# A change to a kernel

A Trainium2 kernel in raw Bass. Each change is traced through the code before it is run; then its result is given, and at the end why.

## The inputs

From the reference program:

~~~python
D_MODEL = 1024
BATCH = 1
SEQ = 1024
DEPTH = 2
SSM_HEADS = 16
SSM_HEAD_DIM = 64
SSM_INNER = SSM_HEADS * SSM_HEAD_DIM
SSM_GROUPS = 2
SSM_STATE = 128
SSM_CONV = 5
SSM_CHUNK = 128
SSM_XBC = SSM_INNER + 2 * SSM_GROUPS * SSM_STATE
POOL_WIDTH = D_MODEL
POOL_WINDOWS = (2, 4, 8, 16)
POOL_GROUP = POOL_WIDTH // len(POOL_WINDOWS)
EVEN_IN = SSM_INNER + SSM_XBC + 2 * SSM_HEADS + POOL_WIDTH
EVEN_MIX = SSM_INNER + POOL_WIDTH
ATT_HEADS = 8
ATT_HEAD_DIM = 64
ATT_BLOCK = 128
REL_BUCKETS = 32
REL_MAX_DIST = 128
FF = 2816
FF_CONV = 3
EPS = 1e-6
N_EVEN = (DEPTH + 1) // 2
N_ODD = DEPTH // 2
kernel_name = 'hybrid_ssd_pool_diffattn_encoder'
~~~

The reference program's inputs, by name, type and shape:

~~~text
x: float32 [1, 1024, 1024]
c: float32 [1, 1024]
norm_g: float32 [2, 4, 1024]
w_ada: float32 [2, 1024, 6144]
b_ada: float32 [2, 6144]
e_w_in: float32 [1, 1024, 3616]
e_conv_w: float32 [1, 5, 1536]
e_conv_b: float32 [1, 1536]
e_dt_bias: float32 [1, 2, 16]
e_a_log: float32 [1, 2, 16]
e_d_skip: float32 [1, 16]
e_ssm_norm: float32 [1, 1024]
e_pool_w: float32 [1, 4, 256, 256]
e_pool_scale: float32 [1, 1024]
e_w_out: float32 [1, 2048, 1024]
o_w_qkv: float32 [1, 1024, 3072]
o_lam_q1: float32 [1, 64]
o_lam_k1: float32 [1, 64]
o_lam_q2: float32 [1, 64]
o_lam_k2: float32 [1, 64]
o_subln: float32 [1, 128]
o_w_o: float32 [1, 1024, 1024]
rel_table: float32 [32, 8]
f_w_up: float32 [2, 1024, 5632]
f_conv_w: float32 [2, 3, 2816]
f_conv_b: float32 [2, 2816]
f_w_down: float32 [2, 2816, 1024]
~~~

## The kernel

This version passes the check below. Parts that the changes do not touch are left out, as marked.

~~~python
from contextlib import ExitStack
import numpy as np
import concourse.bass as bass
from concourse import mybir
P = 128
SEQ = 1024
D = 1024
KT = D // P
CH = SEQ // P
HALF = 512
SSM_HEADS, SSM_HEAD_DIM, SSM_GROUPS, SSM_STATE = 16, 64, 2, 128
HPG = SSM_HEADS // SSM_GROUPS
# ... lines 13 to 25 left out
P_BADA, P_C, P_SSMN, P_PSC, P_SUBLN = 0, 96, 104, 112, 120
P_NG, P_CW = 0, 64
P_FCW, P_FCB, P_CB = 0, 66, 110
U_DT, U_U, U_XS, U_Z = 0, 1, 9, 21
U_OUTB, U_OUTA = 29, 37
U_FFN0, U_ATT, U_WO, U_FFN1 = 45, 111, 135, 143
U_END = 209
ADA_START, ADA_XS, ADA_Z, ADA_END = 8, 24, 34, 48
ADA_PE, ADA_POOL, ADA_DVE = (0, 1, 4), (2, 6), (3, 5, 7)
ADA_IN_XS = (1, 1, 1, 1, 1, 0, 1, 1, 1, 1, 1, 0)
def build(nc, io, out):
    ctx = ExitStack()
    with ctx:
        base = (nc.sbuf_base + 31) // 32 * 32
        KB = 1024
        def at(name, kb, shape, dt=F32):
            return nc.alloc_sbuf_tensor_at(name, shape, dt, offset=base + int(kb * KB))
        def sem(name):
            return ctx.enter_context(nc.semaphore(name))
# ... lines 45 to 51 left out
        AR = 120
# ... lines 53 to 61 left out
        xbc = at("xbc_T", AR, [P, 12, SEQ])
        ada_w = at("ada_w", AR + 48, [P, 2, 8, 256])
        ada_w0 = at("ada_w_first", 32, [P, ADA_START // 2, 8, 512])
        CPW = 1028
        cp = at("conv_in", AR + 64, [P, 2, CPW])
# ... lines 67 to 75 left out
        MS = AR + 82
        ident = at("ident", MS, [P, P])
        ones = at("ones", MS + 0.5, [P, P])
# ... lines 79 to 87 left out
        ada_r = [at("ada_part0", AR + 80.25, [P, 256]), at("ada_part1", MS + 4.25, [P, 256])]
        nlam = at("neg_lam", MS + 3.9375, [P, 8])
        NR = ADA_END - ADA_START
# ... lines 91 to 95 left out
        pG = ctx.enter_context(nc.psum_tensor("psum_gemm", [P, 2, 1024], F32))
        pM = ctx.enter_context(nc.psum_tensor("psum_misc", [P, 2, 1024], F32))
        def scratch(name, shape):
            return nc.dram_tensor(name, shape, F32, kind="Internal").ap()
        z_dram = scratch("z_scratch", [KT, P, SEQ])
# ... lines 101 to 108 left out
        s_xsp = sem("x_moved")
        X_OUT, X_BACK = 32, 48
        s_loaded = [sem("w_loaded0"), sem("w_loaded1")]
        s_hi, s_lo, s_used = sem("w_hi_done"), sem("w_lo_done"), sem("w_used")
# ... lines 113 to 122 left out
        s_adaL, s_mods = [sem("ada_loaded0"), sem("ada_loaded1")], sem("mods_done")
        s_adaP, s_adaV, s_apc, s_avc = (sem("ada_batch_pool"), sem("ada_batch_dve"), sem("ada_step_pool"),
                                        sem("ada_step_dve"))
        s_red = sem("ada_part_summed")
# ... lines 127 to 136 left out
        s_evin = [sem("inproj_evacuated0"), sem("inproj_evacuated1")]
        s_win, s_edge, s_pg = sem("window_sums"), sem("edges_done"), sem("pool_g_done")
        s_ypm, s_ype = sem("yp_product"), sem("yp_evacuated")
        s_yps = [sem("yp_saved0"), sem("yp_saved1")]
        s_dts = sem("dt_saved")
        s_cch, s_conv, s_silu = sem("conv_step"), sem("conv_done"), sem("silu_done")
        s_zs = [sem("z_saved0"), sem("z_saved1")]
# ... lines 144 to 177 left out
        def barrier(eng, who):
            phases[who] = phases.get(who, 0) + 1
            eng.drain().then_inc(s_phase, 1)
            eng.wait_ge(s_phase, 4 * phases[who])
# ... lines 182 to 274 left out
        def residual(who, eng, e, g, a=None, u=None):
# ... lines 276 to 312 left out
        def norm(who, eng, e, src, a, b, between=None, after_first=None):
# ... lines 314 to 457 left out
        def sp_program(sp):
# ... lines 459 to 496 left out
            for u in range(0, U_OUTB):
# ... lines 498 to 503 left out
                if U_XS <= u + 1 < U_Z and not ADA_IN_XS[u + 1 - U_XS]:
                    q = (u + 1 - U_XS) // 6 * 4
                    sp.dma_start(x_dram[q:q + 4].rearrange("k p s -> p k s"), X[:, q:q + 4]).then_inc(s_xsp, 16)
            stream_rest(sp)
        def stream_rest(sp):
# ... lines 509 to 516 left out
            for v in range(3 * ATT_HEADS):
                if v == 2:
                    load_first(sp, 4, U_ATT, [unit_src(wq, 0, 8, c * P, P) for c in (8, 0)])
                if v == 4:
                    sp.wait_ge(s_resV, res_v(4, KT - 1))
                    sp.dma_start(x_dram.rearrange("k p s -> p k s"), X[:]).then_inc(s_xsp, 16)
                h, j = v // 3, v % 3
                load_unit(sp, U_ATT + v, 0, unit_src(wq, 0, 8, (h + 8 * (1, 0, 2)[j]) * P, P))
            for j in range(8):
                if j == 4:
                    sp.wait_ge(s_xsp, X_BACK + 16)
                    sp.wait_ge(s_ol, 2 * KT)
                    sp.dma_start(X[:], x_dram.rearrange("k p s -> p k s")).then_inc(s_xsp, 16)
# ... lines 530 to 556 left out
        def setup_pool(pool):
            pool.memset(ident[:], 0.0).then_inc(s_ident, 1)
            pool.memset(ones[:], 1.0).then_inc(s_ident, 1)
# ... lines 560 to 564 left out
            pool.memset(pick[:, NR - 1:NR], 1.0).then_inc(s_ident, 1)
# ... lines 566 to 574 left out
        def setup_pe(pe):
# ... lines 576 to 581 left out
            pe.matmul(pG[:, 0, 0:2], ones[0:64, :], lamv[0:64, 4:6], start=True, stop=True).then_inc(s_f, 1)
# ... lines 583 to 602 left out
        def setup_act(act):
            act.wait_ge(s_parC, 4)
            act.activation(cs_c[:], par[:, 0, P_C:P_C + 8], ACT.Silu).then_inc(s_cs, 1)
            act.wait_ge(s_f, 1)
            act.activation(nlam[:, 1:3], pG[:, 0, 0:2], ACT.Exp).then_inc(s_lexp, 1)
# ... lines 608 to 633 left out
        def ada_direct_pe(pe, b):
# ... lines 635 to 639 left out
            last.then_inc(s_red, 1)
# ... lines 641 to 649 left out
        def first_mods_dve(dve):
# ... lines 651 to 654 left out
            dve.wait_ge(s_red, ADA_START)
            dve.wait_ge(s_parC, 4)
            dve.tensor_tensor(mods[:, 0:16], pM[:, 1, 512:528], par[:, 0, 0:16], ALU.add).then_inc(s_mods, 1)
            dve.wait_ge(s_mods, 1)
            scale_coef(dve, 0, 0)
            dve.wait_ge(s_small, 1)
        def scale_coef(dve, layer, half):
            m = mods[:, layer * 48 + half * 24 + 8:layer * 48 + half * 24 + 16]
            g = par[:, 1, P_NG + layer * 32 + half * 16:P_NG + layer * 32 + half * 16 + 8]
            dve.scalar_tensor_tensor(coef[:, layer * 4 + half * 2], m, 1.0, g, ALU.add, ALU.mult).then_inc(s_small, 1)
# ... lines 665 to 668 left out
        def ev_in_wait(pe, q, i=0):
            if q >= 2:
                pe.wait_ge(s_evin[q % 2], q // 2 + i)
        def inproj_pe(pe):
            def unit(u, hook=None):
                pe.wait_ge(s_lo, u + 1)
                ev_in_wait(pe, u)
                gemm_tile(pe, u, pG[:, u % 2], rh=Hh, rl=Hl, k_wait=hook).then_inc(s_used, 1)
            def pool_product(n):
                pe.wait_ge(s_pg, 2 * (n + 1))
                g = 3 - n
                for m in range(2):
                    for n in range(2):
                        q = 4 * (3 - g) + 2 * m + n
                        if q >= 3:
                            pe.wait_ge(s_ype, q - 2)
# ... lines 685 to 689 left out
            def hook_of(u):
                def hook(k):
                    if k == 4:
                        for b in ada_of(u - 2)[0 if U_XS <= u - 2 < U_Z else 1:]:
                            ada_pe(pe, b)
                    if k == 5 and u == U_XS:
                        pool_product(3)
# ... lines 697 to 702 stand in the diff
            for u in range(1, U_XS):
                unit(u, hook=hook_of(u))
                if u == 3:
                    pe.wait_ge(s_pconst, 32)
                if u >= 3 and u % 2 == 1:
                    pool_product((u - 3) // 2)
            for u in range(U_XS, U_OUTB):
                unit(u, hook=hook_of(u))
            for b in ada_of(U_OUTB - 2)[1:]:
                ada_pe(pe, b)
        def inproj_act(act):
            act.wait_ge(s_used, 1)
            act.activation(dt_row[96:128, :], pG[96:128, 0, :], ACT.Copy).then_inc(s_evin[0], 1)
            split_hi(act, 2)
            def yp_evac(q):
# ... lines 718 to 722 left out
                act.activation(t[:, m, n * HALF:(n + 1) * HALF],
                               pM[:, (q % 3) // 2, (q % 3) % 2 * HALF:(q % 3) % 2 * HALF + HALF], ACT.Copy,
                               scale=par[:, 0, P_PSC + 2 * g + m:P_PSC + 2 * g + m + 1]).then_inc(s_ype, 1)
            act.wait_ge(s_init, 4)
            for j in range(8):
                u = U_U + j
                act.wait_ge(s_used, u + 1)
# ... lines 730 to 732 left out
                act.activation(up[:, j % 2, 8:8 + SEQ], pG[:, u % 2], ACT.Copy).then_inc(s_evin[u % 2], 1)
# ... lines 734 to 738 left out
            def silu(j):
# ... lines 740 to 742 left out
                act.activation(xbc[:, j], ca[:, j % 2], ACT.Silu).then_inc(s_silu, 1)
            for j in range(12):
                u, s = U_XS + j, j % 2
                act.wait_ge(s_used, u + 1)
                split_hi(act, u + 2)
                act.activation(cp[:, s, 2:2 + SEQ], pG[:, u % 2], ACT.Copy).then_inc(s_evin[u % 2], 1)
                act.wait_ge(s_evin[u % 2], u // 2 + 1)
                if j >= 2:
                    act.wait_ge(s_silu, j - 1)
                else:
                    act.wait_ge(s_yps[s], 48)
                act.activation(ca[:, s], cp[:, s, 0:SEQ], ACT.Identity, bias=par[:, 2, P_CB + j:P_CB + j + 1],
                               scale=par[:, 1, P_CW + j:P_CW + j + 1]).then_inc(s_tap, 1)
                if j:
                    silu(j - 1)
# ... lines 758 to 770 stand in the diff
                dve.memset(up[:, s, 8 + SEQ:UPW], 0.0).then_inc(s_init, 1)
                dve.memset(cp[:, s, 0:2], 0.0).then_inc(s_init, 1)
                dve.memset(cp[:, s, 2 + SEQ:CPW], 0.0).then_inc(s_init, 1)
            dve.wait_ge(s_init, 8)
# ... lines 775 to 778 left out
            for j in range(8):
# ... lines 780 to 793 left out
                dve.scalar_tensor_tensor(pg[:, s], w[:, s, 8:8 + SEQ], 1.0 / POOL_WINDOWS[g],
                                         up[:, s, 8:8 + SEQ], ALU.mult, ALU.subtract).then_inc(s_pg, 1)
                for b in ada_of(u)[1 if j >= 4 else 2:]:
                    ada_dve(dve, b)
            for j in range(12):
# ... lines 799 to 801 left out
                for k in range(1, 5):
                    if k > 1:
                        dve.wait_ge(s_cch, 3 * j + k - 1)
                    dve.scalar_tensor_tensor(ca[:, s], cp[:, s, k:k + SEQ], par[:, 1, P_CW + k * 12 + j:P_CW + k * 12 + j + 1],
                                             ca[:, s], ALU.mult, ALU.add).then_inc(s_cch if k < 4 else s_conv, 1)
# ... lines 807 to 817 stand in the diff
            pool.dma_start(dt_dram, dt_row[96:128, :]).then_inc(s_dts, 16)
            adds = 0
            for j in range(8):
                u, s, g = U_U + j, j % 2, 3 - j // 2
                pool.wait_ge(s_evin[u % 2], u // 2 + 1)
                if j >= 2:
                    pool.wait_ge(s_pg, j - 1)
                for lv, (src, dst, off, lo, hi) in enumerate(((up, ta, None, 1, 1040), (ta, tb, 1, 2, 1039),
# ... lines 826 to 830 left out
                    pool.tensor_tensor(dst[:, s, lo:hi], src[:, s, l:l + n], src[:, s, r:r + n], ALU.add
                                       ).then_inc(s_win, 1)
                    adds += 1
                if u >= 3 and u % 2 == 1:
                    yp_save(pool, (u - 3) // 2)
            yp_save(pool, 3)
# ... lines 837 to 843 stand in the diff
            pool.wait_ge(s_dts, 48)
        def yp_save(pool, n):
            for m in range(2):
                pool.wait_ge(s_ype, 4 * n + 2 * m + 2)
# ... lines 848 to 850 left out
        def load_tiles(pool, dst, dram, n=KT):
            for part, (k0, k1) in enumerate(((0, LOAD_A), (LOAD_A, n))):
                pool.dma_start(dst[:, k0:k1], dram[k0:k1].rearrange("k p s -> p k s")).then_inc(s_ypl[part], 16)
# ... lines 854 to 856 left out
        def mods_pe(pe):
            pe.wait_ge(s_mods, 2)
            for m in range(2):
                mm = pe.transpose(pM[:, 1, m * NR:(m + 1) * NR], ada_r[1][0:NR, m * P:(m + 1) * P], ident[0:NR, 0:NR])
            mm.then_inc(s_red, 1)
        def mods_dve(dve):
            dve.wait_ge(s_red, ADA_END + 1)
            for m in range(2):
                dve.tensor_tensor(mods[:, 16:96].rearrange("p (r m) -> p r m", m=2)[:, :, m], pM[:, 1, m * NR:(m + 1) * NR],
                                  par[:, 0, 16:96].rearrange("p (r m) -> p r m", m=2)[:, :, m], ALU.add).then_inc(s_mods, 1)
            dve.wait_ge(s_mods, 4)
            for l in range(2):
                for h in range(2):
                    if (l, h) != (0, 0):
                        scale_coef(dve, l, h)
                    gate_coef(dve, l, h)
            def shift(n):
                o = SHIFTS[n][0] * 48 + SHIFTS[n][1] * 8
                return mods[:, o:o + 8]
            for n in range(len(SHIFTS)):
                dve.tensor_copy(bhl[:, n, :, 0], shift(n)).then_inc(s_small, 1)
            dve.wait_ge(s_small, 8 + len(SHIFTS))
            for n in range(len(SHIFTS)):
                dve.tensor_tensor(bhl[:, n, :, 1], shift(n), bhl[:, n, :, 0].bitcast(F32), ALU.subtract).then_inc(s_small, 1)
        xS = at("x_S", 0, [P, CH, 1024])
        yS = at("y_S", AR, [P, CH, 1024])
        BS = at("B_S", AR + 48, [P, CH, 256])
        Gm = at("G_scores", AR + 56, [P, 2, SEQ])
        tri = at("tri", AR + 64, [P, 2, P])
# ... lines 886 to 888 left out
        T2 = at("cs_rows", AR + 68, [64, SEQ], F32R)
        csb = at("exp_bias", AR + 72, [P, CH, 32])
        dtT = at("dt_T", AR + 73, [32, SEQ])
        sel = at("sel", AR + 77, [64, 32])
        selR = at("sel_r", AR + 77.25, [64, 32], F32R)
        dskip = at("d_skip", AR + 77.5, [P, 16])
        dtb = at("dt_bias", AR + 77.625, [P, 32])
# ... lines 896 to 910 stand in the diff
        tmp = at("off_tmp", AR + 56, [P, 2, 1024])
        st = at("state", AR + 68, [P, 2, 1024])
        yp_in = at("yp_in", 64, [P, KT, SEQ])
        zT = at("z_T", 0, [P, KT, SEQ])
        acc_o = at("acc_out", AR + 64, [P, SEQ])
        s_sdl, s_sc = sem("ssd_loaded"), sem("ssd_consts")
        s_xst, s_xsc = [sem("xs_T0"), sem("xs_T1")], [sem("xs_copied0"), sem("xs_copied1")]
        s_bt, s_bc = sem("B_transposed"), sem("B_copied")
        s_sp, s_spe, s_cs2, s_csc = (sem("softplus_steps"), sem("softplus_exp"),
                                                  sem("cumsum_done"), sem("cumsum_copied"))
        s_ex, s_T2h, s_T2l = (sem("decays_exp"), sem("cs_rows_hi"),
# ... lines 922 to 925 left out
        s_xw, s_Sp, s_st, s_off, s_tmp, s_yacc = ([sem("xw0"), sem("xw1")], [sem("S0"), sem("S1")],
                                                  [sem("st0"), sem("st1")], [sem("off0"), sem("off1")],
                                                  [sem("offtmp0"), sem("offtmp1")], sem("y_accumulated"))
        s_std2 = [sem("st_decayed0"), sem("st_decayed1")]
# ... lines 930 to 941 stand in the diff
            pool.wait_ge(s_sc, 3)
            for d in range(2):
                pool.affine_select(out=tri[:, d], in_=tri[:, d], compare_op=ALU.is_ge, fill=0.0, base=-d,
                                   pattern=[[1, P]], channel_multiplier=-1).then_inc(s_sc, 1)
            for d, sg in ((0, 1), (1, -1)):
                pool.affine_select(out=mask[:, d], in_=mask[:, d], compare_op=ALU.is_ge, fill=MASKED, base=0,
                                   pattern=[[sg, P]], channel_multiplier=-sg).then_inc(s_sc, 1)
            n = 7
            for half in range(2):
                for d in range(2):
                    pool.wait_ge(s_sc, n)
                    pool.affine_select(out=sel[:, 16 * d:16 * d + 16], in_=sel[:, 16 * d:16 * d + 16],
                                       compare_op=ALU.not_equal, fill=1.0 - 2.0 * d, base=-16 * d - 32 * half,
                                       pattern=[[-1, 16]], channel_multiplier=1).then_inc(s_sc, 1)
                    n += 1
            pool.wait_ge(s_sc, n)
            pool.tensor_copy(maskR[:], mask[:]).then_inc(s_sc, 1)
# ... lines 959 to 1035 stand in the diff
            then(dve.tensor_tensor(z, e, z2, ALU.mult))
            then(dve.tensor_tensor(z2, z, z, ALU.mult))
            then(dve.tensor_scalar(p, z2, 1.0 / 15, None, ALU.mult))
            for k in (13, 11, 9, 7, 5, 3):
                then(dve.scalar_tensor_tensor(p, p, 1.0 / k, z2, ALU.add, ALU.mult))
            then(dve.scalar_tensor_tensor(p, p, 1.0, z, ALU.add, ALU.mult))
            then(dve.tensor_scalar(r, v, 0.0, None, ALU.max))
            then(dve.scalar_tensor_tensor(dtS[:].rearrange("p c h -> p (c h)"), p, 2.0, r, ALU.mult, ALU.add))
# ... lines 1044 to 1091 stand in the diff
                    for n in range(2):
# ... lines 1093 to 1105 stand in the diff
                    act.wait_ge(s_dif[d], h + 1)
                    for c in range(CH):
                        last = act.activation(E_[:, h % 2, d, c * P:(c + 1) * P], pG[:, d, c * P:(c + 1) * P], ACT.Exp,
# ... lines 1109 to 1114 stand in the diff
            pool.dma_start(skew_dram, skew).then_inc(s_fs, 16)
        def diag_dve(dve):
            def evac(h):
                dve.wait_ge(s_y, h + 1)
# ... lines 1119 to 1130 stand in the diff
            for h in range(SSM_HEADS - 4, SSM_HEADS):
                evac(h)
        def heads_of(t, c, d):
            return t[:, c, 16 * d:16 * d + 16].rearrange("p (h o) -> p h o", o=1).to_broadcast([P, 16, 64])
# ... lines 1135 to 1138 left out
        def off_pe(pe):
            def outb_half(j, part):
                u = U_OUTB + j
                if part == 0:
# ... lines 1143 to 1146 left out
                mm = gemm_tile(pe, u, outb_ps(j), rh=Hh, rl=Hl, ks=range(4 * part, 4 * part + 4), k_wait=kw)
                if part == 1:
                    mm.then_inc(s_used, 1)
# ... lines 1150 to 1173 left out
        def off_act(act):
            for k in range(KT):
                if k in (0, LOAD_A):
                    act.wait_ge(s_ypl[k > 0], 16)
                act.activation(Hh[:, k], yp_in[:, k], ACT.Copy).then_inc(s_oh, 1)
            for j in range(8):
                act.wait_ge(s_used, U_OUTB + j + 1)
# ... lines 1181 to 1183 left out
                act.activation(acc_o[:], outb_ps(j), ACT.Copy).then_inc(s_evb, 1)
        def off_pool(pool):
            n = [0]
            def acc(t, d):
# ... lines 1188 to 1191 left out
                pool.tensor_tensor(yS[:, c], yS[:, c], tmp[:, d], ALU.add).then_inc(s_yacc, 1)
# ... lines 1193 to 1215 left out
        def off_dve(dve):
            def yp_lo(k):
                dve.wait_ge(s_oh, k + 1)
                dve.tensor_tensor(Hl[:, k], yp_in[:, k], Hh[:, k].bitcast(F32), ALU.subtract).then_inc(s_ol, 1)
            for t in range(CH):
                for d in range(2):
# ... lines 1222 to 1233 left out
                    if 1 <= t < CH - 1:
# ... lines 1235 to 1239 left out
                        dve.tensor_tensor(st[:, d], st[:, d], pG[:, 0], ALU.add).then_inc(s_st[d], 1)
# ... lines 1241 to 1250 left out
        def outa_pe(pe):
# ... lines 1252 to 1262 left out
            def unit(j, ks):
                mm = gemm_tile(pe, U_OUTA + j, outa_ps(j), rh=Hh, rl=Hl, ks=ks)
                if ks[-1] == KT - 1:
                    mm.then_inc(s_used, 1)
# ... lines 1267 to 1291 left out
        def outa_act(act):
            act.wait_ge(s_used, U_OUTA)
            for k in range(KT):
                act.wait_ge(s_yz, k + 1)
                act.activation(Hh[:, k], O[:, k], ACT.Copy, scale=ssm_norm(k)).then_inc(s_nh, 1)
# ... lines 1297 to 1300 left out
            act.dma_start(X[:], x_dram.rearrange("k p s -> p k s")).then_inc(s_xsp, 16)
            split_hi(act, U_OUTA + 3)
            act.wait_ge(s_R, 2)
            act.activation(row_f[:], pM[:, 1], ACT.Copy).then_inc(s_rowc, 1)
            def ready(j):
                act.wait_ge(s_used, U_OUTA + j + 1)
# ... lines 1307 to 1310 left out
        def outa_dve(dve):
# ... lines 1312 to 1322 left out
            def square(k):
# ... lines 1324 to 1326 left out
                dve.tensor_tensor(sq_sum[:], sq_sum[:], zT[:, k], ALU.add).then_inc(s_addV, 1)
# ... lines 1328 to 1339 left out
            for j in range(8):
                dve.wait_ge(s_used, U_OUTA + j + 1)
# ... lines 1342 to 1345 left out
                dve.tensor_tensor(O[:, j], O[:, j], acc_in[:, j], ALU.add).then_inc(s_eva, 1)
# ... lines 1347 to 1723 left out
        def att_act(act):
# ... lines 1725 to 1762 left out
            def o_std(h):
                act.wait_ge(s_osq, CH * (h + 1))
                act.activation(o_sd[:, h % 2], o_ss[:, h % 2], ACT.Sqrt, bias=eps[:, 0:1], scale=1.0 / P).then_inc(s_osd, 1)
            def v_hi(h):
                act.wait_ge(s_vT, h + 1)
                if h == 0:
                    act.wait_ge(s_xsp, X_BACK + 16)
                act.activation(v_hl[:, h % 2, :, 0], pG[:, 1].rearrange("p (c e) -> p c e", c=CH), ACT.Copy
                               ).then_inc(s_vh, 1)
            def o_copy(h):
                act.wait_ge(s_oT, h + 1)
                act.activation(v_t[:], pG[:, 1], ACT.Copy, scale=nlam[:, 4:5]).then_inc(s_oe, 1)
# ... lines 1775 to 1811 left out
        def o_hi(act, k):
            act.wait_ge(s_ord[k == 6], 16)
            act.activation(Hh[:, k], o_raw[:, k], ACT.Copy).then_inc(s_oh, 1)
        def att_dve(dve):
            def kq_lo(h, j, n):
# ... lines 1817 to 1819 left out
                dve.scalar_tensor_tensor(qk[h % 2][i + 1][:, c], bank(h, j, n), (1.0, -ATT_DH ** -0.5)[j],
                                         qk[h % 2][i][:, c].bitcast(F32), ALU.mult, ALU.subtract).then_inc(s_kql, 1)
# ... lines 1822 to 1846 left out
            def a_lo(g):
                dve.wait_ge(s_aTh, g + 1)
                dve.tensor_tensor(aT[:, g % 2, 1], pG[:, 1].rearrange("p (c q) -> p c q", c=CH),
                                  aT[:, g % 2, 0].bitcast(F32), ALU.subtract).then_inc(s_aTl, 1)
            def o_sum(g):
# ... lines 1852 to 1855 left out
                dve.scalar_tensor_tensor(o_t[:, h % 2, b], pG[:, 0, 256 * i:256 * i + P], inv[:, g % 8, 0:1], o_p[:, i],
                                         ALU.mult, ALU.add).then_inc(s_on, 1)
# ... lines 1858 to 1860 left out
            def v_lo(h):
                dve.wait_ge(s_vh, h + 1)
                dve.tensor_tensor(v_hl[:, h % 2, :, 1], pG[:, 1].rearrange("p (c e) -> p c e", c=CH),
                                  v_hl[:, h % 2, :, 0].bitcast(F32), ALU.subtract).then_inc(s_vl, 1)
            for j in range(2):
                dve.wait_ge(s_kqh, 2 * j + 2)
                i = (2, 0)[j]
                dve.scalar_tensor_tensor(qk[0][i + 1][:], t_kq[j][:], c_in[:, j:j + 1], qk[0][i][:].bitcast(F32), ALU.add,
                                         ALU.subtract).then_inc(s_kql, 2)
# ... lines 1870 to 1896 left out
        def o_lo(dve, k):
            dve.wait_ge(s_oh, KT + k + 1)
            dve.tensor_tensor(Hl[:, k], o_raw[:, k], Hh[:, k].bitcast(F32), ALU.subtract).then_inc(s_ol, 1)
        def att_pool(pool):
# ... lines 1901 to 1905 left out
            pool.wait_ge(s_used, U_ATT)
            load_strip(0)
            load_strip(1)
            for h in range(ATT_HEADS):
# ... lines 1910 to 1919 left out
                if h == 5:
                    pool.wait_ge(s_used, U_WO)
# ... lines 1922 to 1927 left out
        def wo_pe(pe):
# ... lines 1929 to 1942 left out
            unit(0, range(LAST, KT)).then_inc(s_used, 1)
            for j in range(1, 8):
                unit(j, range(KT)).then_inc(s_used, 1)
        def wo_act(act):
            act.wait_ge(s_oT, ATT_HEADS)
            act.activation(Hh[:, LAST], pG[:, 1], ACT.Copy, scale=nlam[:, 4:5]).then_inc(s_oh, 1)
            def ready(j):
                act.wait_ge(s_used, U_WO + j + 1)
# ... lines 1951 to 1953 left out
        def wo_dve(dve):
# ... lines 1955 to 1957 left out
            for j in range(8):
                dve.wait_ge(s_used, U_WO + j + 1)
# ... lines 1960 to 1965 left out
        def out_pe(pe):
            for j in range(KT):
# ... lines 1968 to 1970 left out
                for c in range(CH):
                    last = pe.transpose(pG[:, j % 2, c * P:(c + 1) * P], X[:, j, c * P:(c + 1) * P], ident[:])
                last.then_inc(s_xT, 1)
        def out_act(act):
            for j in range(KT):
                act.wait_ge(s_xT, KT + j + 1)
                act.activation(ost[:, :, j * P:(j + 1) * P], pG[:, j % 2].rearrange("p (c q) -> p c q", c=CH), ACT.Copy
# ... lines 1978 to 1984 left out
        def program(who, e):
            def do(fs):
                if fs.get(who):
                    fs[who](e)
            do(dict(pool=setup_pool, pe=setup_pe, act=setup_act, dve=setup_dve))
# ... lines 1990 to 1999 stand in the diff
            do(dict(pool=outa_pool, pe=outa_pe, act=outa_act, dve=outa_dve))
            if who == "dve":
                ffn_pads_dve(e, 0)
                e.wait_ge(s_xsp, X_BACK)
            residual(who, e, 2, lambda k: coef[:, 1, k:k + 1], a_of(2), U_FFN0)
            do(dict(pe=lambda e: ffn_first_pe(e, 0, U_FFN0)))
            do(dict(act=lambda e: ffn_early_act(e, 0, U_FFN0), dve=lambda e: ffn_first_dve(e, 0, U_FFN0)))
            norm(who, e, 3, X, a_of(2), mod_of(0, 3),
                 after_first=dict(act=lambda e: ffn_first_act(e, 0, U_FFN0)).get(who))
            do(dict(pe=lambda e: ffn_pe(e, 0, U_FFN0), act=lambda e: ffn_act(e, 0, U_FFN0),
                    dve=lambda e: ffn_dve(e, 0, U_FFN0)))
            residual(who, e, 4, lambda k: coef[:, 3, k:k + 1], a_of(4), U_ATT)
            do(dict(pe=att_first_pe))
            do(dict(act=att_early_act, dve=att_early_dve))
            norm(who, e, 5, X, a_of(4), mod_of(1, 0), after_first=dict(act=att_first_act, dve=att_first_dve).get(who))
            do(dict(pool=att_pool, pe=att_pe, act=att_act, dve=att_dve))
            do(dict(pe=wo_pe, act=wo_act, dve=wo_dve))
            if who == "dve":
                e.wait_ge(s_xsp, X_BACK + 32)
# ... lines 2019 to 2075 left out
~~~

## The check

Each version is built for the chip and then run in the instruction-level simulator with its race detector on. The run must end, and the outputs must be finite and agree with the reference within bounds. A version can fail by a data race, a semaphore race, a deadlock, NaN or inf, wrong values, a read of memory that it has not written, or a refusal by the build. The simulator fills memory that was never written with NaN and refuses most reads of bytes that still belong to an earlier tile. The race detector takes semaphore waits and drains, with what follows from them, as order. Queue order serves between TensorE's matmuls and transposes, except in the row-tile case below; on another engine it does not order a compute instruction's write after an earlier compute instruction's read, whatever the distance. It also counts as data races, when nothing orders them, two engines on one PSUM bank and 32-partition quadrant, reads included; two matmuls from different row tiles of one tiling mode into one bank and quadrant; and two Pool instructions in which different Q7 cores both read or both write the same 16 partitions, the cores being counted from each operand's start partition. A wait on an engine's compute instruction covers its earlier compute instructions. Most reads of SBUF or PSUM bytes last written under another tensor's name are refused, padding included.

## Change 1, to the kernel above

~~~diff
--- before.py
+++ after.py
@@ -697,6 +697,12 @@
                     if k == 7 and not U_XS <= u - 1 < U_Z:
                         for b in ada_of(u - 1)[:1]:
                             ada_pe(pe, b)
+                    if U_Z <= u < U_Z + 4 and k in (2, 6):
+                        xs_turn(pe, 2 * (u - U_Z) + k // 6)
+                    if u == U_Z + 4 and k == 2:
+                        dt_turn(pe)
+                    if u == U_Z + 6 and k == 5:
+                        cumsum_pe(pe)
                 return hook
             pe.wait_ge(s_fc, 4)
             unit(0, hook=normed(pe, 0))
@@ -758,13 +764,20 @@
             for j in range(8):
                 u = U_Z + j
                 s = j % 2
+                if j < 4:
+                    xs_copy(act, 2 * j)
+                    xs_copy(act, 2 * j + 1)
+                if j == 4:
+                    softplus_act(act)
+                if j == 7:
+                    decays_act(act)
                 act.wait_ge(s_used, u + 1)
                 split_hi(act, u + 2)
                 if j == 0:
                     silu(11)
                 if j >= 2:
                     act.wait_ge(s_zs[s], 16 * (j // 2))
-                act.activation(cp[:, s, 0:SEQ], pG[:, u % 2], ACT.Silu).then_inc(s_evin[u % 2], 1)
+                act.activation(z_tile(j), pG[:, u % 2], ACT.Silu).then_inc(s_evin[u % 2], 1)
         def inproj_dve(dve):
             for s in range(2):
                 dve.memset(up[:, s, 0:8], 0.0).then_inc(s_init, 1)
@@ -807,11 +820,15 @@
                 for b in ada_of(u):
                     ada_dve(dve, b)
             for j in range(8):
+                if j == 7:
+                    bias_dve(dve)
                 split_lo(dve, U_Z + j + 2)
                 for b in ada_of(U_Z + j):
                     ada_dve(dve, b)
-            dve.wait_ge(s_red, ADA_END)
-            dve.tensor_copy(ada_r[1][0:NR, :], pM[0:NR, 1, 512:768]).then_inc(s_mods, 1)
+                if j in (3, 4):
+                    softplus_dve(dve, j - 3)
+                if j == 5:
+                    cumsum_dve(dve)
         def inproj_pool(pool):
             pool.wait_ge(s_init, 8)
             pool.wait_ge(s_evin[0], 1)
@@ -837,7 +854,11 @@
             for j in range(8):
                 u = U_Z + j
                 pool.wait_ge(s_evin[u % 2], u // 2 + 1)
-                pool.dma_start(z_dram[j], cp[:, j % 2, 0:SEQ]).then_inc(s_zs[j % 2], 16)
+                pool.dma_start(z_dram[j], z_tile(j)).then_inc(s_zs[j % 2], 16)
+                if j == 1:
+                    ssd_loads(pool)
+                if j == 3:
+                    ssd_consts(pool)
             for s in range(2):
                 pool.wait_ge(s_zs[s], 64)
                 pool.wait_ge(s_yps[s], 48)
@@ -896,15 +917,16 @@
         alog = at("a_log", AR + 77.75, [P, 32])
         dtS = at("dt_S", AR + 78, [P, CH, 32])
         offE = at("off_decay", AR + 79, [P, CH, 32])
-        wS = at("state_weight", AR + 80, [P, CH, 32])
-        dec = at("chunk_decay", AR + 81, [P, CH, 32])
-        sp_ = at("softplus", 64, [P, 8, 256])
-        aS = at("a_S", 72, [P, CH, 32])
-        csS = at("cs_S", 73, [P, CH, 32])
-        totS = at("tot_S", 74, [P, CH, 32])
-        arg = at("exp_args", 75, [P, 2, CH, 32])
-        w0 = at("w0", 77, [P, CH, 32])
-        lnd = at("ln_dt", 78, [P, CH, 32])
+        wS = at("state_weight", AR + 74, [P, CH, 32])
+        dec = at("chunk_decay", AR + 73, [P, CH, 32])
+        sp_ = at("softplus", AR, [P, 8, 256])
+        aS = at("a_S", AR + 8, [P, CH, 32])
+        csS = at("cs_S", AR + 9, [P, CH, 32])
+        totS = at("tot_S", AR + 10, [P, CH, 32])
+        arg = at("exp_args", AR + 11, [P, 2, CH, 32])
+        z_out = at("z_out", AR + 24, [P, 2, SEQ])
+        w0 = at("w0", AR + 13, [P, CH, 32])
+        lnd = at("ln_dt", AR + 14, [P, CH, 32])
         E_ = at("decays", 32, [P, 2, 2, SEQ])
         W_ = at("chunk_weights", 48, [P, 4, SEQ])
         xw = at("x_w", AR + 32, [P, 2, 1024])
@@ -930,12 +952,19 @@
         s_yt, s_yz = sem("y_transposed"), sem("y_gated")
         s_rowc = sem("row_factor_copied")
         s_eva = sem("output_evacuated")
+        s_gm = sem("scores_copied")
         NC_CONST = 14
-        def ssd1_pool(pool):
+        def z_tile(j):
+            return cp[:, j % 2, 0:SEQ] if j < 4 else z_out[:, j % 2]
+        def ssd_loads(pool):
+            pool.wait_ge(s_silu, 12)
             pool.dma_start(dtT[:], dt_dram).then_inc(s_sdl, 16)
             pool.dma_start(dskip[:], io["e_d_skip"].to_broadcast([P, 16])).then_inc(s_sdl, 16)
             pool.dma_start(dtb[:], io["e_dt_bias"].rearrange("a b c -> a (b c)").to_broadcast([P, 32])).then_inc(s_sdl, 16)
             pool.dma_start(alog[:], io["e_a_log"].rearrange("a b c -> a (b c)").to_broadcast([P, 32])).then_inc(s_sdl, 16)
+        def ssd_consts(pool):
+            for x in range(2):
+                pool.wait_ge(s_zs[x], 32)
             pool.memset(tri[:], 1.0).then_inc(s_sc, 1)
             pool.memset(mask[:], 0.0).then_inc(s_sc, 1)
             pool.memset(sel[:], 0.0).then_inc(s_sc, 1)
@@ -959,77 +988,80 @@
             pool.tensor_copy(identR[:], ident[:]).then_inc(s_sc, 1)
             pool.tensor_copy(selR[:], sel[:]).then_inc(s_sc, 1)
             assert n + 3 == NC_CONST
-            pool.wait_ge(s_sdl, 64)
-        def ssd1_pe(pe):
+        def xs_turn(pe, c):
+            if c == 0:
+                pe.wait_ge(s_ype, 16)
+                pe.wait_ge(s_silu, 8)
+            else:
+                pe.wait_ge(s_xsc[(c - 1) % 2], (c - 1) // 2 + 1)
+            for j in range(KT):
+                last = pe.transpose(pM[:, 0, j * P:(j + 1) * P], xbc[:, j, c * P:(c + 1) * P], ident[:])
+            last.then_inc(s_xst[c % 2], 1)
+        def dt_turn(pe):
+            pe.wait_ge(s_sdl, 64)
             for c in range(CH):
-                s = c % 2
-                if c >= 2:
-                    pe.wait_ge(s_xsc[s], c // 2)
-                for j in range(KT):
-                    last = pe.transpose(pG[:, s, j * P:(j + 1) * P], xbc[:, j, c * P:(c + 1) * P], ident[:])
-                last.then_inc(s_xst[s], 1)
-                if c == 3:
-                    pe.wait_ge(s_sdl, 64)
-                    for cc in range(CH):
-                        last = pe.transpose(pM[:, 0, cc * 32:(cc + 1) * 32], dtT[:, cc * P:(cc + 1) * P],
-                                            ident[0:32, 0:32])
-                    last.then_inc(s_bt, 1)
-            pe.wait_ge(s_sp, 1)
-            for c in range(CH):
-                for g in range(2):
-                    o = (c % 4) * 256 + g * P
-                    last = pe.transpose(pM[:, c // 4, o:o + P], xbc[:, 8 + g, c * P:(c + 1) * P], ident[:])
+                last = pe.transpose(pM[:, 1, c * 32:(c + 1) * 32], dtT[:, c * P:(c + 1) * P], ident[0:32, 0:32])
             last.then_inc(s_bt, 1)
-            pe.wait_ge(s_xsc[0], 4)
-            pe.wait_ge(s_xsc[1], 4)
+        def cumsum_pe(pe):
+            for x in range(2):
+                pe.wait_ge(s_xsc[x], 4)
             pe.wait_ge(s_sp, 17)
             pe.wait_ge(s_sc, NC_CONST)
             for d in range(2):
-                pe.matmul(pG[:, 0, d * P:(d + 1) * P], tri[:, d], aS[:, :, d * 16:(d + 1) * 16], start=True, stop=True)
-            pe.matmul(pG[:, 0, 512:768], ones[:], aS[:], start=True, stop=True).then_inc(s_cs2, 1)
-            pe.wait_ge(s_bc, 2)
-            for g in range(2):
-                for c in range(CH):
-                    cc = slice(c * P, (c + 1) * P)
-                    last = pe.matmul(pM[:, g, cc], xbc[:, 8 + g, cc], xbc[:, 10 + g, cc], start=True, stop=True)
-                last.then_inc(s_bt, 1)
-            pe.wait_ge(s_csc, 2)
+                pe.matmul(pM[:, 0, d * P:(d + 1) * P], tri[:, d], aS[:, :, d * 16:(d + 1) * 16], start=True, stop=True)
+            pe.matmul(pM[:, 0, 512:768], ones[:], aS[:], start=True, stop=True).then_inc(s_cs2, 1)
+        def cs_rows_pe(pe):
+            pe.wait_ge(s_csc, 3)
             for c in range(CH):
-                last = pe.transpose(pG[0:32, 1, c * P:(c + 1) * P], csS[:, c], ident[:])
+                last = pe.transpose(pM[0:32, 0, c * P:(c + 1) * P], csS[:, c], ident[:])
             last.then_inc(s_cs2, 1)
-        def ssd1_act(act):
+        def scores_pe(pe, g):
             for c in range(CH):
-                act.wait_ge(s_xst[c % 2], c // 2 + 1)
-                if c == 0:
-                    act.wait_ge(s_xsp, X_OUT)
-                act.activation(xS[:, c], pG[:, c % 2], ACT.Copy).then_inc(s_xsc[c % 2], 1)
-                if c == 4:
-                    act.wait_ge(s_sp, 2)
-                    act.activation(sp_[:, 2], sp_[:, 1], ACT.Exp, scale=-1.0).then_inc(s_spe, 1)
-                    act.activation(alog[:], alog[:], ACT.Exp).then_inc(s_spe, 1)
+                cc = slice(c * P, (c + 1) * P)
+                last = pe.matmul(pM[:, 1 - g, cc], xbc[:, 8 + g, cc], xbc[:, 10 + g, cc], start=True, stop=True)
+            last.then_inc(s_bt, 1)
+        def b_turn(pe, h):
+            pe.wait_ge(s_gm, h + 1)
+            for c in range(4 * h, 4 * h + 4):
+                for g in range(2):
+                    o = (c % 4) * 256 + g * P
+                    last = pe.transpose(pM[:, 1 - h, o:o + P], xbc[:, 8 + g, c * P:(c + 1) * P], ident[:])
+            last.then_inc(s_bt, 1)
+        def xs_copy(act, c):
+            act.wait_ge(s_xst[c % 2], c // 2 + 1)
+            if c == 0:
+                act.wait_ge(s_xsp, X_OUT)
+            act.activation(xS[:, c], pM[:, 0], ACT.Copy).then_inc(s_xsc[c % 2], 1)
+        def softplus_act(act):
+            act.wait_ge(s_sp, 2)
+            act.activation(sp_[:, 2], sp_[:, 1], ACT.Exp, scale=-1.0).then_inc(s_spe, 1)
+            act.activation(alog[:], alog[:], ACT.Exp).then_inc(s_spe, 1)
+        def decays_act(act):
             act.wait_ge(s_lndt, 1)
             act.activation(lnd[:], lnd[:], ACT.Ln).then_inc(s_lndt, 1)
             act.wait_ge(s_csc, 7)
             act.activation(offE[:], arg[:, 0], ACT.Exp).then_inc(s_ex, 1)
             act.activation(w0[:], arg[:, 1], ACT.Exp).then_inc(s_ex, 1)
             act.activation(dec[:], totS[:], ACT.Exp).then_inc(s_ex, 1)
-            for g in range(2):
-                act.wait_ge(s_bt, g + 3)
-                act.activation(Gm[:, g], pM[:, g], ACT.Copy)
-            act.wait_ge(s_cs2, 2)
-            act.activation(T2[0:32, :], pG[0:32, 1], ACT.Copy).then_inc(s_T2h, 1)
-        def ssd1_dve(dve):
-            n = [0]
+        def scores_act(act, g):
+            act.wait_ge(s_bt, g + 2)
+            if g == 0:
+                act.wait_ge(s_red, ADA_END)
+            act.activation(Gm[:, g], pM[:, 1 - g], ACT.Copy).then_inc(s_gm, 1)
+        sp_n = [0]
+        def softplus_dve(dve, part):
             def then(ins):
                 ins.then_inc(s_sp, 1)
-                n[0] += 1
-                dve.wait_ge(s_sp, n[0])
+                sp_n[0] += 1
+                dve.wait_ge(s_sp, sp_n[0])
             v, ax, e, d, z, z2, p, r = (sp_[:, k] for k in range(8))
             v3 = v.rearrange("p (c h) -> p c h", c=CH)
-            dve.wait_ge(s_bt, 1)
-            then(dve.tensor_tensor(v3, pM[:, 0, 0:256].rearrange("p (c h) -> p c h", c=CH),
-                                   dtb[:].rearrange("p (o h) -> p o h", o=1).to_broadcast([P, CH, 32]), ALU.add))
-            then(dve.scalar_tensor_tensor(ax, v, -1.0, v, ALU.mult, ALU.max))
+            if part == 0:
+                dve.wait_ge(s_bt, 1)
+                then(dve.tensor_tensor(v3, pM[:, 1, 0:256].rearrange("p (c h) -> p c h", c=CH),
+                                       dtb[:].rearrange("p (o h) -> p o h", o=1).to_broadcast([P, CH, 32]), ALU.add))
+                then(dve.scalar_tensor_tensor(ax, v, -1.0, v, ALU.mult, ALU.max))
+                return
             dve.wait_ge(s_spe, 1)
             then(dve.tensor_scalar(d, e, 2.0, None, ALU.add))
             then(dve.reciprocal(z2, d))
@@ -1044,48 +1076,63 @@
             dve.wait_ge(s_spe, 2)
             na = alog[:].rearrange("p (o h) -> p o h", o=1).to_broadcast([P, CH, 32])
             then(dve.scalar_tensor_tensor(aS[:], dtS[:], -1.0, na, ALU.mult, ALU.mult))
-            assert n[0] == 17, n
+            assert sp_n[0] == 17, sp_n
             dve.tensor_scalar(lnd[:], dtS[:], 1e-37, None, ALU.max).then_inc(s_lndt, 1)
-            dve.wait_ge(s_bt, 2)
-            for h in range(2):
-                dve.tensor_copy(BS[:, 4 * h:4 * h + 4].rearrange("p c n -> p (c n)"), pM[:, h]).then_inc(s_bc, 1)
+        FWD, BWD = slice(0, 16), slice(16, 32)
+        def cumsum_dve(dve):
+            f, b = FWD, BWD
             dve.wait_ge(s_cs2, 1)
-            f, b = slice(0, 16), slice(16, 32)
-            cf = pG[:, 0, 0:128].rearrange("p (c h) -> p c h", c=CH)
-            cb = pG[:, 0, 128:256].rearrange("p (c h) -> p c h", c=CH)
+            cf = pM[:, 0, 0:128].rearrange("p (c h) -> p c h", c=CH)
+            cb = pM[:, 0, 128:256].rearrange("p (c h) -> p c h", c=CH)
             dve.tensor_copy(csS[:, :, f], cf).then_inc(s_csc, 1)
             dve.tensor_copy(csS[:, :, b], cb).then_inc(s_csc, 1)
-            dve.tensor_copy(totS[:].rearrange("p c h -> p (c h)"), pG[:, 0, 512:768]).then_inc(s_csc, 1)
+            dve.tensor_copy(totS[:].rearrange("p c h -> p (c h)"), pM[:, 0, 512:768]).then_inc(s_csc, 1)
             dve.wait_ge(s_csc, 3)
             dve.tensor_copy(arg[:, 0, :, f], csS[:, :, f]).then_inc(s_csc, 1)
             dve.tensor_tensor(arg[:, 0, :, b], totS[:, :, b], csS[:, :, b], ALU.subtract).then_inc(s_csc, 1)
             dve.tensor_tensor(arg[:, 1, :, f], totS[:, :, f], csS[:, :, f], ALU.subtract).then_inc(s_csc, 1)
             dve.tensor_copy(arg[:, 1, :, b], csS[:, :, b]).then_inc(s_csc, 1)
+        def bias_dve(dve):
+            f, b = FWD, BWD
             dve.wait_ge(s_lndt, 2)
+            dve.wait_ge(s_zs[1], 32)
             dve.scalar_tensor_tensor(csb[:, :, f], csS[:, :, f], -1.0, lnd[:, :, f], ALU.mult, ALU.add).then_inc(s_csc, 1)
             dve.tensor_tensor(csb[:, :, b], csS[:, :, b], lnd[:, :, b], ALU.add).then_inc(s_csc, 1)
             dve.wait_ge(s_ex, 3)
             dve.tensor_tensor(wS[:], w0[:], dtS[:], ALU.mult).then_inc(s_csc, 1)
-            dve.wait_ge(s_T2h, 1)
-            dve.tensor_tensor(T2[32:64, :], pG[0:32, 1], T2[0:32, :].bitcast(F32), ALU.subtract).then_inc(s_T2l, 1)
+        def b_copy(dve, h):
+            dve.wait_ge(s_bt, h + 4)
+            dve.tensor_copy(BS[:, 4 * h:4 * h + 4].rearrange("p c n -> p (c n)"), pM[:, 1 - h]).then_inc(s_bc, 1)
         def diag_pe(pe):
             def y_of(h):
                 if h >= 4:
                     pe.wait_ge(s_yev, h - 3)
+                elif h == 0:
+                    pe.wait_ge(s_bc, 2)
+                elif h == 2:
+                    pe.wait_ge(s_mods, 4)
                 pe.wait_ge(s_M, h + 1)
                 ps = pM[:, (h % 4) // 2, (h % 2) * HALF:(h % 2) * HALF + HALF]
                 for c in range(CH):
                     last = pe.matmul(ps[:, c * 64:(c + 1) * 64], W_[:, h % 4, c * P:(c + 1) * P],
                                      xS[:, c, h * 64:(h + 1) * 64], start=True, stop=True)
                 last.then_inc(s_y, 1)
+            cs_rows_pe(pe)
+            for q in (U_OUTB, U_OUTB + 1):
+                ev_in_wait(pe, q)
             for h in range(SSM_HEADS):
                 for d in range(2):
                     hd = 16 * d + h
+                    if h == d == 0:
+                        pe.wait_ge(s_mods, 2)
+                        scores_pe(pe, 0)
                     if h >= 1:
                         pe.wait_ge(s_exp, 2 * h - 1 + d)
                     for n in range(8 if h < 2 else 1):
                         pe.matmul(pG[:, d, n % 2 * HALF:(n % 2 + 1) * HALF], identR[:],
                                   maskR[:, d:d + 1].to_broadcast([P, 4, P]), start=True, stop=True)
+                    if h == d == 0:
+                        pe.wait_ge(s_T2l, 1)
                     for n in range(2):
                         pe.matmul(pG[:, d, n * HALF:(n + 1) * HALF], selR[:, hd:hd + 1].to_broadcast([64, P]),
                                   T2[:, n * HALF:(n + 1) * HALF], start=True, stop=False)
@@ -1093,13 +1140,25 @@
                         o = pG[:, d, n * HALF:(n + 1) * HALF]
                         last = pe.matmul(o, identR[:], maskR[:, d:d + 1].to_broadcast([P, 4, P]), start=False, stop=True)
                     last.then_inc(s_dif[d], 1)
+                if h == 0:
+                    scores_pe(pe, 1)
+                elif h < 3:
+                    b_turn(pe, h - 1)
+                elif h == 3:
+                    pe.wait_ge(s_bc, 1)
+                    mods_pe(pe)
                 if h >= 3:
                     y_of(h - 3)
             y_of(SSM_HEADS - 3)
             y_of(SSM_HEADS - 2)
             y_of(SSM_HEADS - 1)
         def diag_act(act):
+            act.wait_ge(s_cs2, 2)
+            act.activation(T2[0:32, :], pM[0:32, 0], ACT.Copy).then_inc(s_T2h, 1)
+            scores_act(act, 0)
             for h in range(SSM_HEADS):
+                if h == 1:
+                    scores_act(act, 1)
                 for d in range(2):
                     if h >= 2:
                         act.wait_ge((s_sum, s_M)[d], h - 1)
@@ -1109,6 +1168,7 @@
                                               bias=csb[:, c, 16 * d + h:16 * d + h + 1])
                     last.then_inc(s_exp, 1)
         def diag_pool(pool):
+            pool.wait_ge(s_used, U_OUTB)
             load_tiles(pool, yp_in, yp_dram)
             pool.wait_ge(s_fs, 16)
             skew = bass.AP(tensor=f_dram.tensor, offset=P - 1, ap=[[2048, ATT_HEADS], [-1, P], [1, STRIP]])
@@ -1119,12 +1179,24 @@
                 ps = pM[:, (h % 4) // 2, (h % 2) * HALF:(h % 2) * HALF + HALF].rearrange("p (c q) -> p c q", c=CH)
                 dve.scalar_tensor_tensor(yS[:, :, h * 64:(h + 1) * 64], xS[:, :, h * 64:(h + 1) * 64],
                                          dskip[:, h:h + 1], ps, ALU.mult, ALU.add).then_inc(s_yev, 1)
+            dve.wait_ge(s_T2h, 1)
+            dve.tensor_tensor(T2[32:64, :], pM[0:32, 0], T2[0:32, :].bitcast(F32), ALU.subtract).then_inc(s_T2l, 1)
+            dve.wait_ge(s_red, ADA_END)
+            dve.tensor_copy(ada_r[1][0:NR, :], pM[0:NR, 1, 512:768]).then_inc(s_mods, 1)
             for h in range(SSM_HEADS):
+                if h in (1, 2):
+                    b_copy(dve, h - 1)
+                if h == 3:
+                    mods_dve(dve)
+                    for x in range(2):
+                        dve.wait_ge(s_zs[x], 64)
                 dve.wait_ge(s_exp, 2 * h + 2)
                 dve.tensor_tensor(E_[:, h % 2, 1], E_[:, h % 2, 1], E_[:, h % 2, 0], ALU.add).then_inc(s_sum, 1)
                 if h >= 4:
                     evac(h - 4)
                 dve.wait_ge(s_sum, h + 1)
+                if h < 2:
+                    dve.wait_ge(s_gm, h + 1)
                 if h >= 4:
                     dve.wait_ge(s_y, h - 3)
                 dve.tensor_tensor(W_[:, h % 4], E_[:, h % 2, 1], Gm[:, h // HPG], ALU.mult).then_inc(s_M, 1)
@@ -1990,10 +2062,6 @@
             norm(who, e, 0, X, a_of(0), mod_of(0, 0),
                  dict(pool=None, pe=ada_first_pe, act=first_split_act, dve=first_mods_dve)[who])
             do(dict(pool=inproj_pool, pe=inproj_pe, act=inproj_act, dve=inproj_dve))
-            barrier(e, who)
-            do(dict(pe=mods_pe, dve=mods_dve))
-            do(dict(pool=ssd1_pool, pe=ssd1_pe, act=ssd1_act, dve=ssd1_dve))
-            barrier(e, who)
             do(dict(pool=diag_pool, pe=diag_pe, act=diag_act, dve=diag_dve))
             barrier(e, who)
             do(dict(pool=off_pool, pe=off_pe, act=off_act, dve=off_dve))
~~~

### Trace

1. The hunks in order.
 - PE hooks add `xs_turn` (units U_Z..U_Z+3, k 2 and 6), `dt_turn` (U_Z+4) and `cumsum_pe` (U_Z+6).
 - ACT z loop adds `xs_copy`, `softplus_act` and `decays_act`, and writes `z_tile(j)`.
 - DVE z loop adds `softplus_dve`, `cumsum_dve` and `bias_dve`. The `ada_r[1]` copy leaves.
 - Pool z loop saves `z_tile(j)` and adds `ssd_loads` and `ssd_consts`.
 - Addresses: `wS` AR+80 to AR+74, `dec` AR+81 to AR+73; softplus and cumsum buffers move from 64..79 to AR..AR+15; new `z_out` at AR+24.
 - New `s_gm`; the ssd1 functions are split.
 - diag_pe/act/dve take over the cs rows, scores, B transposes and mods. diag_pool waits on `s_used`.
 - Program: two barriers, ssd1 and the separate mods phase are removed.

2. xs turns. `xs_turn(pe, c)` writes `pM[:, 0]` and increments `s_xst[c % 2]`; `xs_copy` waits c // 2 + 1 and increments `s_xsc`.
 - c=0: PE waits `s_ype` 16 and `s_silu` 8. c=1: `s_xsc[0]` ≥ 1. c=7: `s_xsc[0]` ≥ 4.
 - ACT at j runs copies 2j and 2j+1 before waiting `s_used` for U_Z+j, while PE produces both inside that same unit. No cycle forms.
 - The xS write over X waits `s_xsp` ≥ 32, the two SP transfers out.

3. Does softplus overwrite live xbc? `sp_` is AR..AR+8, tiles 0 and 1. Part 0 waits `s_bt` 1, which `dt_turn` gives after the eight xs turns on the same PE queue. That wait covers the earlier transposes.
 - Cumsum buffers in AR+8..AR+15 follow from the same order.
 - `z_out` (AR+24..32, tiles 6 and 7) is first written at ACT j=4, after `softplus_act` waited `s_sp` 2, so it too follows the turns.

4. Waits in the z loop.
 - DVE j=3 needs `s_bt` 1. PE unit U_Z+4 needs `split_lo` of U_Z+4 (DVE j=2), plus `s_sdl` 64 from Pool at j=1.
 - ACT j=4 waits `s_sp` 2; DVE j=4 first needs the U_Z+6 split, which ACT makes after that wait and `s_used`. It then runs to `s_sp` 17.
 - PE `cumsum_pe` in unit U_Z+6 needs 17, `s_sc` 14 and both `s_xsc` 4. DVE j=5 consumes `s_cs2` 1 and raises `s_csc` to 7.
 - ACT j=7 waits 7, then raises `s_lndt` and `s_ex`; DVE j=7 uses both before its split. All of this drains.

5. Constants over cp. cp spans AR+64 to AR+72 plus 32 bytes.
 - `ssd_consts` waits both `s_zs` 32, so z tiles 0..3 have left cp.
 - T2 (AR+68..72) is written after `s_cs2` 2, which follows `s_sc` 14 and therefore those waits.
 - csb starts at AR+72 and meets the last bytes of slot 1; `dve.wait_ge(s_zs[1], 32)` closes this.

6. PSUM in diag.
 - Scores 0 takes `pM[:, 1]` after `s_mods` 2, the ada row copy. Scores 1 takes `pM[:, 0]` after PE waited `s_T2l`.
 - b_turn 0 and 1 wait `s_gm` 1 and 2. mods_pe waits `s_bc` 1. y_of(0) waits `s_bc` 2 and y_of(2) waits `s_mods` 4.
 - `s_bt` runs 1 (dt), 2, 3 (scores), 4, 5 (B), matching `g + 2` and `h + 4`. pG waits for both z evacuations through `ev_in_wait`.

7. Does diag stall at h=1..3? DVE h=1 needs `s_bt` 4, from PE at the end of h=1, which needs `s_exp` 2 and `s_gm` 1. ACT h=1 first needs `s_bt` 3, from PE at the end of h=0. DVE h=3 needs `s_red` ADA_END+1; PE gives it after `s_exp` 6, from ACT h=2, which needs only `s_sum` 1 and `s_M` 1 from DVE. These proceed.
 - Gm over ada_w is covered by `act.wait_ge(s_red, ADA_END)`.
 - yS evacuation over z_out waits both `s_zs` 64.

8. The moved pair. `dec` is [P, 8, 32] fp32, 1024 bytes: AR+73..AR+74. `wS` is AR+74..AR+75. They now overlap dtT (AR+73..77). dtT is read by `dt_turn`, and `dec` is written after `s_csc` 7, which descends from PE work after it. So dtT does no harm. The move also clears `ada_part0` at AR+80.25, which overlapped the old wS and is live during in-projection.

9. Who else owns AR+73..75, later? `st = at("state", AR + 68, [P, 2, 1024])` is 2 * 1024 * 4 = 8192 bytes, AR+68..AR+76. Slot 0 is AR+68..72 and slot 1 is AR+72..76. All of `dec` and all of `wS` lie in `st[:, 1]`. At the old addresses, AR+80 and AR+81, both lay above it.

10. Are `dec` and `wS` still needed once st is written? They are the chunk decay and the state weight; nothing in diag reads them, and the diff copies them nowhere.
 - The off phase has `heads_of(t, c, d)`, indexing a [.., c, 16d..] table per chunk, and the semaphores `s_xw` and `s_std2` ("st_decayed"). The printed update `st[:, d] = st[:, d] + pG[:, 0]` runs for 1 ≤ t < 7, so the state is set at t=0 and must be decayed by `dec` from t=1.
 - The exact consuming lines (1193..1215, 1222..1250) are left out, but no printed line uses either table elsewhere.

11. Run it for d=1. At t=0 the backward state is stored into `st[:, 1]`, 4096 bytes per partition over `dec` and `wS`. At t=1 the decay reads `dec[:, c, 16:32]`: bytes last written under the name `state`. The same holds for every later step, and for any `wS` read that weights x after t=0. Most reads under another name are refused, such as these.
 - A `wS` read on another engine could also be unordered with the t=0 store, since x weights for the next chunk may be prepared early. Whether a wait orders that pair is in unseen lines. The decay read must follow the state store for the recurrence to make sense, so the name clash there does not depend on timing.

12. Remaining places. `load_tiles` into yp_in at 64 waits `s_used` U_OUTB, so all in-projection gemms are finished. E_ and W_ writes follow `s_dif` from PE after those units. Nothing further appears.

13. Weighing. The in-projection overlap and diag order close on their waits. The fault is the placement of `dec` and `wS` inside `st[:, 1]`: the off phase overwrites them at t=0 and needs them from t=1. The forecast is a refused read of bytes that now belong to `state`. A data race between that store and an early `wS` read is the second possibility, and wrong values would follow if neither were caught.

Verdict before the run: it reads memory that it has not written, or goes out of bounds (chance of passing: 4 in 100).

### Result

The version failed with a data race.

~~~text
RaceCondition: Single-core race (core 0)
WRITE(state_128) without proper synchronization with prior op READ(state_weight_114) which is Pool instruction #90, but this WRITE is only synchronized with Pool instructions through #89.
Prior Instruction I-20092 :  PL TensorTensor wait:S[S0]>=1 out=[dt.float32@x_w_126_set:[[2048, 128], [1, 1024]]] in=[dt.float32@x_S_96_set+1024:[[8192, 128], [1, 1024]], dt.float32@state_weight_114_set+32:[[256, 128], [1, 16], [0, 64]]] op=AluOpType.mult  update:S[xw0]++1
Current Instruction I-17077 : DVE TensorCopy wait:S[S1]>=1 out=[dt.float32@state_128_set+1024:[[2048, 128], [1, 1024]]] in=[dt.float32@psum_gemm_set:[[2048, 128], [1, 1024]]]  update:S[st1]++1
~~~

## Trying a fix

Steps 9 to 11 found it: `state_128+1024` is `st[:, 1]`, and the DVE store (I-17077) meets the Pool #90 read of `state_weight_114+32` (I-20092); only #89 is covered. `wS` and `dec` need places outside `st`; the old ones do if their writes await the last ada sum.

~~~diff
--- before.py
+++ after.py
@@ -918,6 +918,6 @@
         dtS = at("dt_S", AR + 78, [P, CH, 32])
         offE = at("off_decay", AR + 79, [P, CH, 32])
-        wS = at("state_weight", AR + 74, [P, CH, 32])
-        dec = at("chunk_decay", AR + 73, [P, CH, 32])
+        wS = at("state_weight", AR + 80, [P, CH, 32])
+        dec = at("chunk_decay", AR + 81, [P, CH, 32])
         sp_ = at("softplus", AR, [P, 8, 256])
         aS = at("a_S", AR + 8, [P, CH, 32])
@@ -1043,4 +1043,5 @@
             act.activation(offE[:], arg[:, 0], ACT.Exp).then_inc(s_ex, 1)
             act.activation(w0[:], arg[:, 1], ACT.Exp).then_inc(s_ex, 1)
+            act.wait_ge(s_red, ADA_END)
             act.activation(dec[:], totS[:], ACT.Exp).then_inc(s_ex, 1)
         def scores_act(act, g):
~~~

AR+80 to AR+82 lies above `st`, so both tables should survive the off phase. The `s_red` wait orders `dec` after the PE reads of `ada_part0`, and `s_ex` 3 passes that order to `wS`. PE reaches the last sum without ACT or DVE at j=7, so no cycle appears. The main risk is a left-out small tile near AR+81.25 that is still live, or a second fault behind this one. Chance of passing: 76 in 100.

The patched version passed the check.

The pass confirms that tables outside `st` remove the race and that the added wait closes no cycle. The patched version was not run on a chip. It cures the fault, but takes back the two address lines. At j=7 ACT's split and last z evacuation, and DVE's `wS` product and split, now follow the last ada sum. That PE reads `ada_part0` is a guess at left-out lines. The later `s_red` wait in `scores_act` is now redundant.

## Why change 1 failed

A write must be ordered after every earlier read of its bytes; a wait that covers Pool's preceding instruction leaves this read open. That race rule is the checker's. The Trainium skill's architecture page calls unsynchronised access by independent engines a real hazard, so a chip could use state values as weights; not run. Before the change, addresses above the state kept the pair apart.

The trace in hindsight. Step 9 found the overlap, and step 10 the later need of the tables. The wrong step is the ranking in 13, drawn from step 11: "The decay read must follow the state store" was used to rank a refused read of `dec` first, and the unordered `wS` read was left as "the second possibility". A refusal needs a read after the store. The store itself must first be ordered after every earlier read of those bytes; step 11 named that pair but left its order to the unseen lines. Step 11 also said that any `wS` read that weights x after t=0 would be refused. The reported read weights chunk 1 for direction 0, and the checker found it as a prior read that the store does not wait for.

The printed clues were the per-direction pairs `s_xw`, `s_Sp`, `s_st` and the two-slot `xw`. They suggest that the direction 1 store likely waits only for its own product, so Pool's next direction 0 weighting may already be issued. The message bears this out: the store waits `S[S1]>=1`, and the read, at `state_weight_114_set+32`, increments `xw0`.

Step 8 was also incomplete: `ada_part0` at AR+80.25..81.25 overlapped the old `dec` at AR+81 as well as the old `wS`. The patched version returns to both places and so needs its wait if PE reads `ada_part0` as guessed; no run left the wait out. Step 4 has one order reversed: `decays_act` raises `s_lndt` before it waits `s_csc` for 7, not after; its conclusion that the loop drains does not change.

To carry over. When a table is moved under a buffer that a later phase writes, check first whether that first write is ordered after every engine's outstanding reads of the table. Then ask whether the table is still read after that write: if it is, no wait helps, and the table needs other bytes.
